# A change to a kernel

A Trainium2 kernel in Tile. Each change is traced through the code before it is run; then its result is given, and at the end why.

## The inputs

From the reference program:

~~~python
D_MODEL = 1024
BATCH = 1
SEQ = 1024
DEPTH = 1
D_INNER = 2 * D_MODEL
D_ATTN = D_INNER // 2
D_SSM = D_INNER - D_ATTN
SB_HEAD_DIM = 64
SB_HEADS = D_ATTN // SB_HEAD_DIM
SSM_HEAD_DIM = 64
SSM_HEADS = D_SSM // SSM_HEAD_DIM
SSM_GROUPS = 2
SSM_STATE = 128
CONV_WIDTH = 4
SSD_CHUNK = 128
Q_BLOCK = 128
NORM_EPS = 1e-6
D_XBC = D_SSM + 2 * SSM_GROUPS * SSM_STATE
D_PROJ = 4 * D_ATTN + D_XBC + SSM_HEADS + D_SSM
DT_MIN = 1e-3
DT_MAX = 1e-1
kernel_name = "hybrid_stickbreak_ssd_layer"
_drawn_inputs = setup_inputs
def setup_inputs(seed: int = 0) -> dict:
    key = jax.random.key(seed)
    ks = jax.random.split(key, 16)
    f = jnp.float32
    nrm = jax.random.normal
    x = nrm(ks[0], (BATCH, SEQ, D_MODEL), f)
    c = nrm(ks[1], (BATCH, D_MODEL), f)
    w_ada = nrm(ks[2], (DEPTH, D_MODEL, 3 * D_MODEL), f) * D_MODEL ** -0.5
    b_ada = 0.02 * nrm(ks[3], (DEPTH, 3 * D_MODEL), f)
    norm_in_gain = 1.0 + 0.1 * nrm(ks[4], (DEPTH, D_MODEL), f)
    w_in = nrm(ks[5], (DEPTH, D_MODEL, D_PROJ), f) * D_MODEL ** -0.5
    conv_w = nrm(ks[6], (DEPTH, CONV_WIDTH, D_XBC), f) * CONV_WIDTH ** -0.5
    conv_b = 0.02 * nrm(ks[7], (DEPTH, D_XBC), f)
    dt0 = jnp.exp(jax.random.uniform(ks[8], (DEPTH, SSM_HEADS), f, math.log(DT_MIN), math.log(DT_MAX)))
    dt_bias = dt0 + jnp.log(-jnp.expm1(-dt0))
    a_log = jnp.log(jax.random.uniform(ks[9], (DEPTH, SSM_HEADS), f, 1.0, 16.0))
    d_skip = 1.0 + 0.1 * nrm(ks[10], (DEPTH, SSM_HEADS), f)
    sb_norm_gain = 1.0 + 0.1 * nrm(ks[11], (DEPTH, D_ATTN), f)
    ssm_norm_gain = 1.0 + 0.1 * nrm(ks[12], (DEPTH, D_SSM), f)
    w_out = nrm(ks[13], (DEPTH, D_INNER, D_MODEL), f) * D_INNER ** -0.5
    norm_f_gain = 1.0 + 0.1 * nrm(ks[14], (D_MODEL,), f)
    return {"x": x, "c": c, "w_ada": w_ada, "b_ada": b_ada, "norm_in_gain": norm_in_gain,
            "w_in": w_in, "conv_w": conv_w, "conv_b": conv_b, "dt_bias": dt_bias,
            "a_log": a_log, "d_skip": d_skip, "sb_norm_gain": sb_norm_gain,
            "ssm_norm_gain": ssm_norm_gain, "w_out": w_out, "norm_f_gain": norm_f_gain}
def setup_inputs(seed=0):
    import zlib
    import numpy as np
    out = dict(_drawn_inputs(seed))
    spreads = {}
    factors = {'conv_b': 7.982, 'd_skip': 4.35}
    for name, (base, spread) in spreads.items():
        noise = np.random.default_rng([zlib.crc32(name.encode()), seed]).standard_normal(out[name].shape)
        drawn = base * np.exp(spread * noise) if base else spread * noise
        out[name] = jnp.asarray(drawn.astype(out[name].dtype))
    for name, factor in factors.items():
        out[name] = (out[name] * factor).astype(out[name].dtype)
    return out
~~~

## The kernel

This version passes the check below.

~~~python
from contextlib import ExitStack
import concourse.bass as bass
import concourse.tile as tile
from concourse import mybir
from concourse.masks import make_identity
from concourse._compat import with_exitstack
F32 = mybir.dt.float32
F32R = mybir.dt.float32r
AF = mybir.ActivationFunctionType
ALU = mybir.AluOpType
AX = mybir.AxisListType
P = 128
S = 1024
D = 1024
KT = 8
TB = 8
HALF = 512
DP = 6672
EPS = 1e-6
C_Q, C_K, C_V, C_Z, C_XBC, C_DT, C_ZS = 0, 1024, 2048, 3072, 4096, 5632, 5648
@with_exitstack
def hybrid_layer_kernel(
    ctx: ExitStack,
    tc: tile.TileContext,
    x: bass.AP,
    c: bass.AP,
    w_ada: bass.AP,
    b_ada: bass.AP,
    norm_in_gain: bass.AP,
    w_in: bass.AP,
    conv_w: bass.AP,
    conv_b: bass.AP,
    dt_bias: bass.AP,
    a_log: bass.AP,
    d_skip: bass.AP,
    sb_norm_gain: bass.AP,
    ssm_norm_gain: bass.AP,
    w_out: bass.AP,
    norm_f_gain: bass.AP,
    out: bass.AP,
):
    nc = tc.nc
    V, A, G, T, SP = nc.vector, nc.scalar, nc.gpsimd, nc.tensor, nc.sync
    cp = ctx.enter_context(tc.tile_pool(name="cp", bufs=1))
    hp = ctx.enter_context(tc.tile_pool(name="hp", bufs=1))
    wp = ctx.enter_context(tc.tile_pool(name="wp", bufs=2))
    sp = ctx.enter_context(tc.tile_pool(name="sp", bufs=2))
    dr = ctx.enter_context(tc.tile_pool(name="dr", bufs=1, space=bass.MemoryType.DRAM))
    pj = ctx.enter_context(tc.tile_pool(name="pj", bufs=3, space=bass.MemoryType.PSUM))
    pz = ctx.enter_context(tc.tile_pool(name="pz", bufs=2, space=bass.MemoryType.PSUM))
    pt = ctx.enter_context(tc.tile_pool(name="pt", bufs=2, space=bass.MemoryType.PSUM))
    pv = ctx.enter_context(tc.tile_pool(name="pv", bufs=1, space=bass.MemoryType.PSUM))
    uid = [0]
    def mk(pool, tag, shape, dtype=F32, bufs=None):
        uid[0] += 1
        kw = {} if bufs is None else {"bufs": bufs}
        return pool.tile(shape, dtype, tag=tag, name=f"{tag}_{uid[0]}", **kw)
    def const(name, shape, dtype=F32):
        return cp.tile(shape, dtype, tag=name, name=name)
    def big(dtype=F32):
        return mk(sp, "big", [P, S], dtype, bufs=8)
    def bank(pool, tag):
        return mk(pool, tag, [P, HALF])
    rows = mk(sp, "cbm", [P, 2, P], bufs=2)[:, 0, :]
    SP.dma_start(rows[0:8, :], c.rearrange("o (k p) -> (o k) p", p=P))
    SP.dma_start(rows[8:24, :], b_ada[:, 0:2048].rearrange("o (k p) -> (o k) p", p=P))
    SP.dma_start(rows[24:32, :], norm_in_gain.rearrange("o (k p) -> (o k) p", p=P))
    ident = const("ident", [P, P])
    make_identity(nc, ident)
    ones = const("ones", [P, P])
    G.memset(ones, 1.0)
    eps_t = const("eps_t", [P, 2])
    G.memset(eps_t[:, 0:1], EPS)
    G.memset(eps_t[:, 1:2], 4.0 * EPS)
    pr = bank(pv, "pv")
    T.transpose(pr[:, :32], rows[0:32, :], ident[0:32, 0:32])
    cols = const("cols", [P, P])
    V.tensor_copy(cols[:, 0:32], pr[:, :32])
    cact = const("cact", [P, 8])
    A.activation(cact, cols[:, 0:8], AF.Tanh, scale=0.5)
    V.scalar_tensor_tensor(cact, cact, 1.0, cols[:, 0:8], op0=ALU.add, op1=ALU.mult)
    V.tensor_scalar_mul(cact, cact, 0.5)
    def late_consts():
        tri = const("tri", [P, P])
        G.affine_select(out=tri, in_=ones, compare_op=ALU.is_ge, fill=0.0, base=0,
                        pattern=[[1, P]], channel_multiplier=-1)
        tmp4 = mk(sp, "st", [P, 4, P], bufs=2)
        trigt = tmp4[:, 0, :]
        G.affine_select(out=trigt, in_=ones, compare_op=ALU.is_gt, fill=0.0, base=0,
                        pattern=[[-1, P]], channel_multiplier=1)
        rowb = tmp4[:, 1, :]
        G.dma_start(rowb[0:48, :], conv_w.rearrange("o t (k p) -> (o t k) p", p=P))
        G.dma_start(rowb[48:60, :], conv_b.rearrange("o (k p) -> (o k) p", p=P))
        G.dma_start(rowb[60:68, :], sb_norm_gain.rearrange("o (k p) -> (o k) p", p=P))
        G.dma_start(rowb[68:76, :], ssm_norm_gain.rearrange("o (k p) -> (o k) p", p=P))
        dsk = const("dsk", [8, 2])
        G.dma_start(dsk, d_skip.rearrange("o (k e) -> (o k) e", e=2))
        dtb = const("dtb", [P, 16])
        G.dma_start(dtb, dt_bias.broadcast_to([P, 16]))
        alog = const("alog", [P, 16])
        G.dma_start(alog, a_log.broadcast_to([P, 16]))
        dsk_rows = tmp4[0:8, 2, :]
        V.tensor_copy(dsk_rows.rearrange("k (e r) -> k e r", e=2),
                      dsk.unsqueeze(2).broadcast_to([8, 2, 64]))
        pr = bank(pv, "pv")
        T.transpose(pr[:, :76], rowb[0:76, :], ident[0:76, 0:76])
        V.tensor_copy(cols[:, 32:108], pr[:, :76])
        pr = bank(pv, "pv")
        T.transpose(pr[:, :8], dsk_rows, ident[0:8, 0:8])
        dcol = const("dcol", [P, 8])
        V.tensor_copy(dcol, pr[:, :8])
        cw = const("cw", [P, 60])
        V.tensor_scalar_mul(cw, cols[:, 32:92], 0.5)
        aneg = const("aneg", [P, 16])
        A.activation(aneg, alog, AF.Exp)
        V.tensor_scalar_mul(aneg, aneg, -1.0)
        return tri, trigt, tmp4[:, 3, :], dtb, dcol, cw, aneg
    def run(gen):
        for _ in gen:
            pass
    def chain(*gens):
        for g_ in gens:
            yield from g_
    def weave(*parts, until_first=False):
        live = [[g_, tot, 0.0] for g_, tot in parts]
        head = live[0]
        while live if not until_first else head in live:
            it = min(live, key=lambda z: z[2] / z[1])
            try:
                it[2] += next(it[0])
            except StopIteration:
                live.remove(it)
    h_hi, h_lo = [None] * KT, [None] * KT
    def split_w(raw, hi_ap, lo_ap):
        A.copy(hi_ap, raw)
        G.tensor_tensor(lo_ap, raw, hi_ap.bitcast(F32), op=ALU.subtract)
    def wtile(dtype, tag):
        return mk(wp, tag, [P, S], dtype)
    last_w = [None]
    def load_f(col):
        raw = wtile(F32, "raw")
        last_w[0] = SP.dma_start(raw[:, :KT * P].rearrange("p (k f) -> p k f", f=P),
                                 w_in[0][:, col:col + P].rearrange("(k p) f -> p k f", p=P))
        return raw
    def split_f(raw):
        n = KT * P
        whi, wlo = wtile(F32R, "whi"), wtile(F32R, "wlo")
        split_w(raw[:, :n], whi[:, :n], wlo[:, :n])
        return whi, wlo
    def mm_f(ps, whi, wlo, k):
        ws = slice(k * P, (k + 1) * P)
        for n, (w, h) in enumerate(((whi, h_hi[k]), (whi, h_lo[k]), (wlo, h_hi[k]))):
            for b in range(2):
                T.matmul(ps[b], w[:, ws], h[:, b * HALF:(b + 1) * HALF],
                         start=(k == 0 and n == 0), stop=(k == KT - 1 and n == 2))
    def inproj_f(col, res):
        whi, wlo = split_f(load_f(col))
        ps = [bank(pj, "pj"), bank(pj, "pj")]
        for k in range(KT):
            mm_f(ps, whi, wlo, k)
            yield 1.3
        res.append(ps)
    def inproj_v(vc, with_dt, v_tiles, dt_raw):
        n = 272 if with_dt else 256
        wts = {}
        for k0, k1 in (((0, 3), (3, 6), (6, 8)) if with_dt else ((0, 4), (4, 8))):
            nk = k1 - k0
            if k0 < 6:
                raw, whi, wlo = wtile(F32, "raw"), wtile(F32R, "whi"), wtile(F32R, "wlo")
            else:
                raw, whi, wlo = big(), big(F32R), big(F32R)
            rv = raw[:, :nk * n].rearrange("p (k f) -> p k f", f=n)
            rs = slice(k0 * P, k1 * P)
            SP.dma_start(rv[:, :, :256], w_in[0][rs, C_V + vc * 256:C_V + (vc + 1) * 256]
                         .rearrange("(k p) f -> p k f", p=P))
            if with_dt:
                SP.dma_start(rv[:, :, 256:272], w_in[0][rs, C_DT:C_DT + 16]
                             .rearrange("(k p) f -> p k f", p=P))
            split_w(raw[:, :nk * n], whi[:, :nk * n], wlo[:, :nk * n])
            for k in range(k0, k1):
                wts[k] = (whi, wlo, slice((k - k0) * n, (k - k0 + 1) * n))
        for i in range(TB):
            ps = bank(pj, "pj")
            ts_ = slice(i * P, (i + 1) * P)
            for k in range(KT):
                whi, wlo, ws = wts[k]
                T.matmul(ps[:, :n], h_hi[k][:, ts_], whi[:, ws], start=(k == 0), stop=False)
                T.matmul(ps[:, :n], h_hi[k][:, ts_], wlo[:, ws], start=False, stop=False)
                T.matmul(ps[:, :n], h_lo[k][:, ts_], whi[:, ws], start=False, stop=(k == KT - 1))
            for j in range(2):
                A.copy(v_tiles[j][:, i * P:(i + 1) * P], ps[:, j * P:(j + 1) * P])
            if with_dt:
                V.tensor_tensor(dt_raw[:, i, :], ps[:, 256:272], dtb, op=ALU.add)
            yield 2.6
    def v_alloc():
        return [mk(sp, "v", [P, S], bufs=3) for _ in range(2)]
    xt = []
    ssq = const("ssq", [P, TB])
    rstd = const("rstd", [P, TB])
    for i in range(TB):
        t = big()
        SP.dma_start(t, x[0, i * P:(i + 1) * P, :])
        xt.append(t)
    def aw_tile(k, s):
        n = 2 * k + s
        if n < 8:
            tag = f"h{'hl'[s]}{7 - k}"
            return hp.tile([P, KT, P], F32, tag=tag, name=f"aw{n}")
        tag, bufs = (("bc", 4), ("v", 3), ("bc", 4), ("v", 3), ("bc", 4), ("v", 3), ("bc", 4), ("be", 3))[n - 8]
        return mk(sp, tag, [P, KT, P], bufs=bufs)
    aws = []
    first = []
    for k in range(KT):
        pair = []
        for s in range(2):
            aw = aw_tile(k, s)
            SP.dma_start(aw, w_ada[0][:, s * D + k * P:s * D + (k + 1) * P]
                         .rearrange("(k p) f -> p k f", p=P))
            pair.append(aw)
        aws.append(pair)
        if k < 2:
            first.append(load_f(C_XBC + (10 if k == 0 else 8) * P))
    for i in range(TB):
        junk = mk(sp, "om", [P, 1028], bufs=2)
        A.activation(junk[:, :S], xt[i], AF.Square, accum_out=ssq[:, i:i + 1])
        A.activation(rstd[:, i:i + 1], ssq[:, i:i + 1], AF.Sqrt, scale=1.0 / D, bias=eps_t[:, 0:1])
        V.reciprocal(rstd[:, i:i + 1], rstd[:, i:i + 1])
        V.tensor_scalar_mul(xt[i], xt[i], rstd[:, i:i + 1])
    shc = const("shc", [P, 8])
    gsc = const("gsc", [P, 8])
    for n in range(2):
        whi, wlo = mk(sp, "sq", [P, S], F32R, bufs=2), mk(sp, "be", [P, S], F32R, bufs=3)
        split_w(first[n], whi, wlo)
        first[n] = (whi, wlo)
    ps_c = [bank(pj, "pj"), bank(pj, "pj")]
    ps_b = [bank(pj, "pj"), bank(pz, "pz")]
    def modulate(k):
        pa = bank(pv, "pv")
        for kk in range(KT):
            T.matmul(pa[:, 1:2], aws[k][1][:, kk, :], cact[:, kk:kk + 1],
                     start=(kk == 0), stop=(kk == KT - 1))
        acc = mk(sp, "cd", [P, P], bufs=2)
        V.tensor_scalar_mul(acc, aws[k][0][:, 0, :], cact[:, 0:1])
        for kk in range(1, KT):
            V.scalar_tensor_tensor(acc, aws[k][0][:, kk, :], cact[:, kk:kk + 1], acc,
                                   op0=ALU.mult, op1=ALU.add)
        T.matmul(pa[:, 0:1], acc, ones[:, 0:1], start=True, stop=True)
        V.tensor_tensor(shc[:, k:k + 1], pa[:, 0:1], cols[:, 8 + k:9 + k], op=ALU.add)
        V.tensor_tensor(gsc[:, k:k + 1], pa[:, 1:2], cols[:, 16 + k:17 + k], op=ALU.add)
        V.tensor_scalar(gsc[:, k:k + 1], gsc[:, k:k + 1], 1.0, cols[:, 24 + k:25 + k],
                        op0=ALU.add, op1=ALU.mult)
        hh = hp.tile([P, S], F32R, tag=f"hh{k}", name=f"hh{k}")
        hl = hp.tile([P, S], F32R, tag=f"hl{k}", name=f"hl{k}")
        hf = mk(sp, "at", [P, S], bufs=2)
        for hb in range(2):
            ptt = bank(pt, "pt")
            for q in range(4):
                i = hb * 4 + q
                T.transpose(ptt[:, q * P:(q + 1) * P], xt[i][:, k * P:(k + 1) * P], ident)
            sl = slice(hb * HALF, (hb + 1) * HALF)
            A.activation(hf[:, sl], ptt, AF.Identity, scale=gsc[:, k:k + 1], bias=shc[:, k:k + 1])
        V.tensor_copy(hh, hf)
        V.tensor_tensor(hl[:, :HALF], hf[:, :HALF], hh[:, :HALF].bitcast(F32), op=ALU.subtract)
        G.tensor_tensor(hl[:, HALF:], hf[:, HALF:], hh[:, HALF:].bitcast(F32), op=ALU.subtract)
        h_hi[k], h_lo[k] = hh, hl
    modulate(0)
    for k in range(KT):
        if k + 1 < KT:
            modulate(k + 1)
        mm_f(ps_c, *first[0], k)
        mm_f(ps_b, *first[1], k)
    tri, trigt, acT, dtb, dcol, cw, aneg = late_consts()
    def conv_post(j, ps, dst):
        u = mk(sp, "om", [P, 1028], bufs=2)
        G.memset(u[:, 0:3], 0.0)
        for b in range(2):
            A.copy(u[:, 3 + b * HALF:3 + (b + 1) * HALF], ps[b])
        V.tensor_scalar(dst, u[:, 3:3 + S], cw[:, 36 + j:37 + j], cw[:, 48 + j:49 + j],
                        op0=ALU.mult, op1=ALU.add)
        for tap in range(2, -1, -1):
            V.scalar_tensor_tensor(dst, u[:, tap:tap + S], cw[:, 12 * tap + j:12 * tap + j + 1],
                                   dst, op0=ALU.mult, op1=ALU.add)
        th = mk(sp, "th", [P, S], bufs=1)
        A.activation(th, dst, AF.Tanh)
        V.scalar_tensor_tensor(dst, th, 1.0, dst, op0=ALU.add, op1=ALU.mult)
    def conv_tile(j, dst):
        res = []
        yield from inproj_f(C_XBC + j * P, res)
        conv_post(j, res[0], dst)
    u_d = dr.tile([KT, P, S], F32, tag="u_d", name="u_d")
    y_d = dr.tile([KT, P, S], F32, tag="y_d", name="y_d")
    sq_s = mk(sp, "sq", [P, S], bufs=2)
    xs = [None] * 8
    Cg, Bg = [None, None], [None, None]
    Cg[0] = mk(sp, "bc", [P, S], bufs=4)
    Bg[0] = mk(sp, "bc", [P, S], bufs=4)
    conv_post(10, ps_c, Cg[0])
    conv_post(8, ps_b, Bg[0])
    v_cur = v_alloc()
    tmp3 = mk(sp, "st", [P, 4, P], bufs=2)
    dt_raw = tmp3[:, 3, :].rearrange("p (i h) -> p i h", h=16)
    run(inproj_v(0, True, v_cur, dt_raw))
    def xs_tiles(js):
        for j in js:
            xs[j] = big()
            yield from conv_tile(j, xs[j])
    def bc_tiles(g):
        Cg[g] = mk(sp, "bc", [P, S], bufs=4)
        yield from conv_tile(10 + g, Cg[g])
        Bg[g] = mk(sp, "bc", [P, S], bufs=4)
        yield from conv_tile(8 + g, Bg[g])
    dt_f = dt_raw.rearrange("p i h -> p (i h)")
    ex = tmp3[:, 0, :]
    V.scalar_tensor_tensor(ex, dt_f, -1.0, dt_f, op0=ALU.mult, op1=ALU.min)
    A.activation(ex, ex, AF.Exp)
    den = tmp3[:, 1, :]
    V.tensor_scalar_add(den, ex, 2.0)
    V.reciprocal(den, den)
    V.tensor_tensor(ex, ex, den, op=ALU.mult)
    usq = den
    V.tensor_tensor(usq, ex, ex, op=ALU.mult)
    ser = tmp3[:, 2, :]
    NT = 10
    V.tensor_scalar(ser, usq, 1.0 / (2 * NT + 1), 1.0 / (2 * NT - 1), op0=ALU.mult, op1=ALU.add)
    for n in range(NT - 2, -1, -1):
        V.tensor_tensor(ser, ser, usq, op=ALU.mult)
        V.tensor_scalar_add(ser, ser, 1.0 / (2 * n + 1))
    V.tensor_tensor(ser, ser, ex, op=ALU.mult)
    dt_t = const("dt_t", [P, TB, 16])
    dt_tf = dt_t.rearrange("p i h -> p (i h)")
    V.tensor_scalar(dt_tf, dt_f, 0.0, None, op0=ALU.max)
    V.scalar_tensor_tensor(dt_tf, ser, 2.0, dt_tf, op0=ALU.mult, op1=ALU.add)
    ld = tmp3[:, 1, :].rearrange("p (i h) -> p i h", h=16)
    ldf = ld.rearrange("p i h -> p (i h)")
    V.tensor_tensor(ld, dt_t, aneg.unsqueeze(1).broadcast_to([P, TB, 16]), op=ALU.mult)
    pr = bank(pt, "pt")
    T.matmul(pr[:, 0:P], tri, ldf, start=True, stop=True)
    T.matmul(pr[:, P:2 * P], trigt, ldf, start=True, stop=True)
    T.matmul(pr[:, 2 * P:3 * P], ldf, tri, start=True, stop=True)
    acum = const("acum", [P, TB, 16])
    V.tensor_copy(acum.rearrange("p i h -> p (i h)"), pr[:, 0:P])
    dte = const("dte", [P, TB, 16])
    A.activation(dte.rearrange("p i h -> p (i h)"), pr[:, P:2 * P], AF.Exp)
    V.tensor_copy(acT, pr[:, 2 * P:3 * P])
    acT_d = dr.tile([P, P], F32, tag="acT_d", name="acT_d")
    A.dma_start(acT_d, acT)
    run(xs_tiles(range(0, 4)))
    def ssd_group(g):
        Ct, Bt = Cg[g], Bg[g]
        st = None
        hs = slice(8 * g, 8 * g + 8)
        for ch in range(TB):
            ts_ = slice(ch * P, (ch + 1) * P)
            abc = mk(sp, "be", [P, 8, P], bufs=3)
            r0 = ch * 16 + 8 * g
            A.dma_start(abc, acT_d[r0:r0 + 8, :].unsqueeze(0).broadcast_to([P, 8, P]))
            m = mk(sp, "at", [P, 8, P], bufs=2)
            for h in range(8):
                V.tensor_scalar(m[:, h, :], abc[:, h, :], acum[:, ch, 8 * g + h:8 * g + h + 1], 0.0,
                                op0=ALU.subtract, op1=ALU.min)
            A.activation(m, m, AF.Exp)
            A.activation(abc, abc, AF.Exp)
            cd = mk(sp, "cdy", [P, 8], bufs=2)
            V.tensor_copy(cd, abc[:, :, P - 1])
            pc = bank(pt, "pt")
            T.matmul(pc[:, 0:P], Bt[:, ts_], Ct[:, ts_], start=True, stop=True)
            T.transpose(pc[:, P:2 * P], Bt[:, ts_], ident)
            cbm = mk(sp, "cbm", [P, 2, P], bufs=2)
            V.tensor_tensor(cbm[:, 0, :], pc[:, 0:P], tri, op=ALU.mult)
            V.tensor_copy(cbm[:, 1, :], pc[:, P:2 * P])
            V.tensor_tensor(m, m, cbm[:, 0:1, :].broadcast_to([P, 8, P]), op=ALU.mult)
            px = bank(pt, "pt")
            for j in range(4):
                T.transpose(px[:, j * P:(j + 1) * P], xs[4 * g + j][:, ts_], ident)
            xd = mk(sp, "yo", [P, 2, 8, 64], bufs=2)
            V.tensor_tensor(xd[:, 0], px.rearrange("p (h r) -> p h r", r=64),
                            dt_t[:, ch, hs].unsqueeze(2).broadcast_to([P, 8, 64]), op=ALU.mult)
            py = bank(pz, "pz")
            if ch > 0:
                G.tensor_tensor(abc, abc, Ct[:, ts_].unsqueeze(1).broadcast_to([P, 8, P]), op=ALU.mult)
            for j in range(4):
                for e in range(2):
                    h = 2 * j + e
                    po = py[64 * e:64 * e + 64, j * P:(j + 1) * P]
                    T.matmul(po, xd[:, 0, h, :], m[:, h, :], start=True, stop=(ch == 0))
                if ch > 0:
                    for e in range(2):
                        h = 2 * j + e
                        po = py[64 * e:64 * e + 64, j * P:(j + 1) * P]
                        T.matmul(po, st[:, h, :], abc[:, h, :], start=False, stop=True)
            for j in range(4):
                jj = 4 * g + j
                V.scalar_tensor_tensor(xs[jj][:, ts_], xs[jj][:, ts_], dcol[:, jj:jj + 1],
                                       py[:, j * P:(j + 1) * P], op0=ALU.mult, op1=ALU.add)
            if ch < TB - 1:
                G.tensor_tensor(xd[:, 1], xd[:, 0],
                                dte[:, ch, hs].unsqueeze(2).broadcast_to([P, 8, 64]), op=ALU.mult)
                pst = bank(pv, "pv")
                T.matmul(pst, cbm[:, 1, :], xd[:, 1].rearrange("p h r -> p (h r)"), start=True, stop=True)
                nst = mk(sp, "st", [P, 8, 64], bufs=2)
                psv = pst.rearrange("p (h r) -> p h r", r=64)
                if ch == 0:
                    V.tensor_copy(nst, psv)
                else:
                    V.tensor_tensor(nst, st, cd.unsqueeze(2).broadcast_to([P, 8, 64]), op=ALU.mult)
                    V.tensor_tensor(nst, nst, psv, op=ALU.add)
                st = nst
            yield 3.4
    def gate_ssm(j):
        res = []
        yield from inproj_f(C_ZS + j * P, res)
        ps = res[0]
        th = mk(sp, "th", [P, S], bufs=1)
        for b in range(2):
            sl = slice(b * HALF, (b + 1) * HALF)
            A.activation(th[:, sl], ps[b], AF.Tanh, scale=0.5)
            V.scalar_tensor_tensor(th[:, sl], th[:, sl], 1.0, ps[b], op0=ALU.add, op1=ALU.mult)
        V.tensor_tensor(xs[j], xs[j], th, op=ALU.mult)
        SP.dma_start(u_d[j], xs[j])
        if j == 0:
            A.activation(sq_s, xs[j], AF.Square)
        else:
            sq = mk(sp, "om", [P, 1028], bufs=2)
            A.activation(sq[:, :S], xs[j], AF.Square)
            G.tensor_tensor(sq_s, sq_s, sq[:, :S], op=ALU.add)
    def row_rstd(sq, eps_i, name):
        pr_ = bank(pt, "pt")
        for i in range(TB):
            T.matmul(pr_[:, i:i + 1], sq[:, i * P:(i + 1) * P], ones[:, 0:1], start=True, stop=True)
        r = const(name, [P, TB])
        A.activation(r, pr_[:, 0:TB], AF.Sqrt, scale=1.0 / D, bias=eps_t[:, eps_i:eps_i + 1])
        V.reciprocal(r, r)
        return r
    sq_a_box = []
    def chunks(w):
        if w <= 512:
            return [(0, max(w, 256))]
        if w == 640:
            return [(0, 384), (384, 256)]
        return [(0, 512), (512, w - 512)] if w != 768 else [(0, 512), (512, 256)]
    def qk(p, box):
        qs, k1 = [None, None], [None, None]
        res = []
        yield from inproj_f(C_Q + p * P, res)
        ps = res.pop()
        for e in range(2):
            qs[e] = big(F32R)
        for b in range(2):
            sl = slice(b * HALF, (b + 1) * HALF)
            for e in range(2):
                lo, hi = 64 * e, 64 * e + 64
                ol, oh = 64 * (1 - e), 64 * (1 - e) + 64
                A.copy(qs[e][lo:hi, sl], ps[b][lo:hi, :])
                V.tensor_tensor(qs[e][ol:oh, sl], ps[b][lo:hi, :], qs[e][lo:hi, sl].bitcast(F32),
                                op=ALU.subtract)
        yield from inproj_f(C_K + p * P, res)
        ps = res.pop()
        k2 = mk(sp, "bc", [P, S], F32R, bufs=4)
        for e in range(2):
            k1[e] = big(F32R)
        for b in range(2):
            sl = slice(b * HALF, (b + 1) * HALF)
            for e in range(2):
                lo, hi = 64 * e, 64 * e + 64
                ol, oh = 64 * (1 - e), 64 * (1 - e) + 64
                A.copy(k1[e][lo:hi, sl], ps[b][lo:hi, :])
                V.tensor_copy(k1[e][ol:oh, sl], ps[b][lo:hi, :])
                V.tensor_tensor(k2[lo:hi, sl], ps[b][lo:hi, :], k1[e][lo:hi, sl].bitcast(F32),
                                op=ALU.subtract)
        box[p] = (qs, k1, k2)
    zgs = {}
    def zgate(p):
        res = []
        yield from inproj_f(C_Z + p * P, res)
        ps = res.pop()
        zg = mk(sp, "bc", [P, S], bufs=4)
        for b in range(2):
            sl = slice(b * HALF, (b + 1) * HALF)
            A.activation(zg[:, sl], ps[b], AF.Tanh, scale=0.5)
            V.scalar_tensor_tensor(zg[:, sl], zg[:, sl], 1.0, ps[b], op0=ALU.add, op1=ALU.mult)
        V.tensor_scalar(zg, zg, cols[:, 92 + p:93 + p], 0.5, op0=ALU.mult, op1=ALU.mult)
        zgs[p] = zg
    def attn_block(pav, qs, k1, k2, v_t, i, q):
        W = (i + 1) * P
        ats = []
        for e in range(2):
            lo, hi = 64 * e, 64 * e + 64
            be = mk(sp, "be", [P, S], bufs=3)
            om = mk(sp, "om", [P, 1028], bufs=2)
            G.memset(om[:, W:W + 1], 1.0)
            for (c0, cw_) in chunks(W):
                pzt = bank(pz, "pz")
                T.matmul(pzt[:, :cw_], qs[e][:, i * P:(i + 1) * P], k1[e][:, c0:c0 + cw_],
                         start=True, stop=False)
                T.matmul(pzt[:, :cw_], qs[e][lo:hi, i * P:(i + 1) * P], k2[lo:hi, c0:c0 + cw_],
                         start=False, stop=True)
                use = min(cw_, W - c0)
                A.activation(be[:, c0:c0 + use], pzt[:, :use], AF.Sigmoid, scale=0.125)
                A.activation(om[:, c0:c0 + use], pzt[:, :use], AF.Sigmoid, scale=-0.125)
            G.affine_select(out=be[:, W - P:W], in_=be[:, W - P:W], compare_op=ALU.is_gt,
                            fill=0.0, base=0, pattern=[[-1, P]], channel_multiplier=1)
            G.affine_select(out=om[:, W - P:W], in_=om[:, W - P:W], compare_op=ALU.is_gt,
                            fill=1.0, base=0, pattern=[[-1, P]], channel_multiplier=1)
            omr = om[:, 0:W][:, ::-1]
            V.tensor_tensor_scan(omr, omr, omr, 1.0, op0=ALU.mult, op1=ALU.bypass)
            V.tensor_tensor(be[:, :W], be[:, :W], om[:, 1:W + 1], op=ALU.mult)
            at = mk(sp, "at", [P, S], bufs=2)
            for j0 in range(0, i + 1, 4):
                j1 = min(i + 1, j0 + 4)
                ptt = bank(pt, "pt")
                for j in range(j0, j1):
                    T.transpose(ptt[:, (j - j0) * P:(j - j0 + 1) * P], be[:, j * P:(j + 1) * P], ident)
                if e == 0:
                    A.copy(at[:, j0 * P:j1 * P], ptt[:, :(j1 - j0) * P])
                else:
                    V.tensor_copy(at[:, j0 * P:j1 * P], ptt[:, :(j1 - j0) * P])
            ats.append(at)
            yield 0.35 * (i + 1)
        for j in range(i + 1):
            for e in range(2):
                T.matmul(pav[64 * e:64 * e + 64, q * P:(q + 1) * P],
                         v_t[:, j * P + 64 * e:j * P + 64 * e + 64],
                         ats[e][:, j * P:(j + 1) * P], start=(j == 0), stop=(j == i))
        yield 0.001
    def attn(p, box, v_t, late=False):
        qs, k1, k2 = box.pop(p)
        yo = mk(sp, "yo", [P, S], bufs=2)
        if p == 0:
            sq_a_box.append(mk(sp, "sq", [P, S], bufs=2))
        sq_a = sq_a_box[0]
        for hb in (1, 0):
            pav = bank(pv, "pv")
            for q in (3, 2, 1, 0):
                yield from attn_block(pav, qs, k1, k2, v_t, 4 * hb + q, q)
            sl = slice(hb * HALF, (hb + 1) * HALF)
            if p == 0:
                A.activation(sq_a[:, sl], pav, AF.Square)
            else:
                sq = mk(sp, "th", [P, S], bufs=1)
                A.activation(sq[:, sl], pav, AF.Square)
                G.tensor_tensor(sq_a[:, sl], sq_a[:, sl], sq[:, sl], op=ALU.add)
            if late:
                A.copy(yo[:, sl], pav)
            else:
                V.tensor_tensor(yo[:, sl], pav, zgs[p][:, sl], op=ALU.mult)
        if late:
            yos[p] = yo
        else:
            SP.dma_start(y_d[p], yo)
    yos = {}
    def gate_late(p):
        yield from zgate(p)
        V.tensor_tensor(yos[p], yos[p], zgs[p], op=ALU.mult)
        SP.dma_start(y_d[p], yos[p])
    row = {}
    def gate_row():
        gate_b = mk(sp, "sq", [P, S], bufs=2)
        for k in range(KT):
            gw = wtile(F32, "raw")
            SP.dma_start(gw[:, :D], w_ada[0][k * P:(k + 1) * P, 2048:3072])
            if k == 0:
                V.tensor_scalar_mul(gate_b, gw[:, :D], cact[:, 0:1])
            else:
                V.scalar_tensor_tensor(gate_b, gw[:, :D], cact[:, k:k + 1], gate_b,
                                       op0=ALU.mult, op1=ALU.add)
            yield 0.3
        gw = wtile(F32, "raw")
        SP.dma_start(gw[0:1, :D], b_ada[:, 2048:3072])
        V.tensor_tensor(gate_b[0:1, :], gate_b[0:1, :], gw[0:1, :D], op=ALU.add)
        for b in range(2):
            sl = slice(b * HALF, (b + 1) * HALF)
            pg = bank(pj, "pj")
            T.matmul(pg, ones, gate_b[:, sl], start=True, stop=True)
            V.tensor_copy(gate_b[:, sl], pg)
        yield 1.7
        row["gate"] = gate_b
    def load_wout(base, hi_t, lo_t, tags=("raw",)):
        for k in range(KT):
            raw = wtile(F32, tags[k % len(tags)])
            SP.dma_start(raw[:, :D], w_out[0][base + k * P:base + (k + 1) * P, :])
            A.copy(hi_t[k], raw[:, :D])
            (G if k % 2 else V).tensor_tensor(lo_t[k], raw[:, :D], hi_t[k].bitcast(F32), op=ALU.subtract)
    def load_y(src, i, gain):
        yr = mk(sp, "bc", [P, KT, P], bufs=4)
        V.tensor_copy(yr[:, 0, 0:1], mark)
        SP.dma_start(yr, src[:, :, i * P:(i + 1) * P].rearrange("k p t -> p k t"))
        if gain is not None:
            G.tensor_tensor(yr, yr, cols[:, gain:gain + 8].unsqueeze(2).broadcast_to([P, KT, P]), op=ALU.mult)
        yh = wtile(F32R, "whi")[:, :S]
        yl = wtile(F32R, "wlo")[:, :S]
        yf = yr.rearrange("p k t -> p (k t)")
        A.copy(yh, yf)
        V.tensor_tensor(yl, yf, yh.bitcast(F32), op=ALU.subtract)
        return yh, yl
    def outproj(yh, yl, w_h, w_l, res):
        ps = [bank(pj, "pj"), bank(pj, "pj")]
        for k in range(KT):
            ks = slice(k * P, (k + 1) * P)
            for n, (y, w) in enumerate(((yh, w_h[k]), (yh, w_l[k]), (yl, w_h[k]))):
                for b in range(2):
                    T.matmul(ps[b], y[:, ks], w[:, b * HALF:(b + 1) * HALF],
                             start=(k == 0 and n == 0), stop=(k == KT - 1 and n == 2))
            yield 1.3
        res.append(ps)
    t2_d = dr.tile([TB, P, D], F32, tag="t2_d", name="t2_d")
    mark = const("mark", [P, 1])
    def out_ssm():
        V.tensor_copy(mark, zgs[7][:, 0:1])
        wo_h = [hp.tile([P, S], F32R, tag=f"hh{k}", name=f"woh{k}") for k in range(KT)]
        wo_l = [hp.tile([P, S], F32R, tag=f"hl{k}", name=f"wol{k}") for k in range(KT)]
        with tc.issue_after(last_w[0].ins):
            load_wout(1024, wo_h, wo_l, ("raw", "whi", "wlo"))
        for i in range(TB):
            with tc.issue_after(last_w[0].ins):
                yh, yl = load_y(u_d, i, 100)
            res = []
            yield from outproj(yh, yl, wo_h, wo_l, res)
            ps = res[0]
            t2 = mk(sp, "bc", [P, S], bufs=4)
            V.tensor_copy(t2[:, 0:1], mark)
            with tc.issue_after(last_w[0].ins):
                SP.dma_start(t2, x[0, i * P:(i + 1) * P, :])
            t3 = mk(sp, "th", [P, S], bufs=1)
            for b in range(2):
                sl = slice(b * HALF, (b + 1) * HALF)
                V.scalar_tensor_tensor(t3[:, sl], ps[b], r_s[:, i:i + 1], row["gate"][:, sl],
                                       op0=ALU.mult, op1=ALU.mult)
            G.tensor_tensor(t2, t2, t3, op=ALU.add)
            SP.dma_start(t2_d[i], t2)
    weave((ssd_group(0), 27.0), (chain(bc_tiles(1), xs_tiles(range(4, 8))), 62.0))
    box = {}
    weave((ssd_group(1), 27.0), (chain(*[gate_ssm(j) for j in range(4)], qk(0, box)), 63.0))
    weave((attn(0, box, v_cur[0]), 25.0),
          (chain(zgate(0), *[gate_ssm(j) for j in range(4, 8)], qk(1, box)), 73.0))
    r_s = row_rstd(sq_s, 1, "r_s")
    for p in range(1, 7):
        v_here = v_cur[p % 2]
        parts, tot = ([zgate(p)], 31.0) if p < 6 else ([], 21.0)
        if p % 2 == 1:
            v_cur = v_alloc()
            parts.append(inproj_v((p + 1) // 2, False, v_cur, None))
            tot += 21.0
        if p == 2:
            parts.append(gate_row())
            tot += 4.0
        parts.append(qk(p + 1, box))
        weave((attn(p, box, v_here, p == 6), 25.0), (chain(*parts), tot))
    tail = chain(gate_late(6), zgate(7), out_ssm())
    weave((attn(7, box, v_cur[1]), 55.0), (tail, 104.0), until_first=True)
    r_a = row_rstd(sq_a_box[0], 0, "r_a")
    gf_b = mk(sp, "v", [P, S], bufs=3)
    SP.dma_start(gf_b, norm_f_gain.unsqueeze(0).broadcast_to([P, D]))
    slots = [("big", 8)] * 8 + [("v", 3)] * 2 + [("be", 3)] * 3 + [("at", 2)] * 2 + [("sq", 2)]
    wa = [mk(sp, t_, [P, S], F32R, bufs=n_) for t_, n_ in slots]
    for w_ in wa[10:]:
        V.tensor_copy(w_[:, 0:2], r_a[:, 0:2])
    wa_h, wa_l = wa[0::2], wa[1::2]
    with tc.issue_after(last_w[0].ins):
        load_wout(0, wa_h, wa_l)
    run(tail)
    fs = const("fs", [P, TB])
    for i in range(TB):
        yh, yl = load_y(y_d, i, None)
        res = []
        run(outproj(yh, yl, wa_h, wa_l, res))
        ps = res[0]
        t2 = mk(sp, "om", [P, 1028], bufs=2)[:, :S]
        V.tensor_copy(t2[:, 0:1], r_a[:, i:i + 1])
        SP.dma_start(t2, t2_d[i])
        r = mk(sp, "yo", [P, S], bufs=2)
        for b in range(2):
            sl = slice(b * HALF, (b + 1) * HALF)
            V.scalar_tensor_tensor(r[:, sl], ps[b], r_a[:, i:i + 1], row["gate"][:, sl],
                                   op0=ALU.mult, op1=ALU.mult)
        V.tensor_tensor(r, r, t2, op=ALU.add)
        sq = mk(sp, "th", [P, S], bufs=1)
        A.activation(sq, r, AF.Square, accum_out=fs[:, i:i + 1])
        A.activation(fs[:, i:i + 1], fs[:, i:i + 1], AF.Sqrt, scale=1.0 / D, bias=eps_t[:, 0:1])
        V.reciprocal(fs[:, i:i + 1], fs[:, i:i + 1])
        V.scalar_tensor_tensor(r, r, fs[:, i:i + 1], gf_b, op0=ALU.mult, op1=ALU.mult)
        SP.dma_start(out[0, i * P:(i + 1) * P, :], r)
_INS = ["x", "c", "w_ada", "b_ada", "norm_in_gain", "w_in", "conv_w", "conv_b", "dt_bias", "a_log",
        "d_skip", "sb_norm_gain", "ssm_norm_gain", "w_out", "norm_f_gain"]
_OUTS = [((1, S, D), "float32")]
def kernel(**inputs):
    import numpy as _np
    import concourse.bacc as _bacc
    import concourse.tile as _tile
    from concourse import mybir as _mybir
    from concourse.bass_utils import run_bass_kernel_spmd as _run
    nc = _bacc.Bacc("TRN2", target_bir_lowering=False, num_devices=1)
    arrays, args = {}, []
    for name in _INS:
        a = _np.ascontiguousarray(inputs[name])
        arrays[f"in_{name}_dram"] = a
        args.append(nc.dram_tensor(f"in_{name}_dram", a.shape, _mybir.dt.from_np(a.dtype), kind="ExternalInput").ap())
    for i, (shape, dtype) in enumerate(_OUTS):
        dt = _mybir.dt.from_np(_np.dtype(dtype))
        args.append(nc.dram_tensor(f"out_{i}_dram", shape, dt, kind="ExternalOutput").ap())
    with _tile.TileContext(nc, schedule_with_timeline_sim=True) as tc:
        hybrid_layer_kernel(tc, *args)
    r = _run(nc, [arrays], core_ids=[0])
    got = tuple(r.results[0][f"out_{i}_dram"] for i in range(len(_OUTS)))
    return got[0]
~~~

## The check

Each version is built for the chip and then run in the instruction-level simulator with its race detector on. The run must end, and the outputs must be finite and agree with the reference within bounds. A version can fail by a data race, a semaphore race, a deadlock, NaN or inf, wrong values, a read of memory that it has not written, or a refusal by the build. The simulator fills memory that was never written with NaN and refuses most reads of bytes that still belong to an earlier tile. Tile gives a tile its slot at its first write; tiles of one tag take their slots in the order in which the code first writes them, while other ready work may be reordered; a deadlock over slots is found when the kernel is built.

## Change 1, to the kernel above

~~~diff
--- before.py
+++ after.py
@@ -581,8 +581,11 @@
             A.copy(hi_t[k], raw[:, :D])
             (G if k % 2 else V).tensor_tensor(lo_t[k], raw[:, :D], hi_t[k].bitcast(F32), op=ALU.subtract)
     def load_y(src, i, gain):
-        yr = mk(sp, "bc", [P, KT, P], bufs=4)
-        V.tensor_copy(yr[:, 0, 0:1], mark)
+        if gain is not None and i < 3:
+            yr = mk(sp, "big", [P, KT, P], bufs=8)
+        else:
+            yr = mk(sp, "bc", [P, KT, P], bufs=4)
+        V.tensor_copy(yr[:, 0, 0:1], marks[0 if gain is not None else 6])
         SP.dma_start(yr, src[:, :, i * P:(i + 1) * P].rearrange("k p t -> p k t"))
         if gain is not None:
             G.tensor_tensor(yr, yr, cols[:, gain:gain + 8].unsqueeze(2).broadcast_to([P, KT, P]), op=ALU.mult)
@@ -603,9 +606,9 @@
             yield 1.3
         res.append(ps)
     t2_d = dr.tile([TB, P, D], F32, tag="t2_d", name="t2_d")
-    mark = const("mark", [P, 1])
+    marks = {n: const(f"mark{n}", [P, 1]) for n in (0, 2, 6)}
     def out_ssm():
-        V.tensor_copy(mark, zgs[7][:, 0:1])
+        V.tensor_copy(marks[0], zgs[7][:, 0:1])
         wo_h = [hp.tile([P, S], F32R, tag=f"hh{k}", name=f"woh{k}") for k in range(KT)]
         wo_l = [hp.tile([P, S], F32R, tag=f"hl{k}", name=f"wol{k}") for k in range(KT)]
         with tc.issue_after(last_w[0].ins):
@@ -616,8 +619,8 @@
             res = []
             yield from outproj(yh, yl, wo_h, wo_l, res)
             ps = res[0]
-            t2 = mk(sp, "bc", [P, S], bufs=4)
-            V.tensor_copy(t2[:, 0:1], mark)
+            t2 = big() if i < 3 else mk(sp, "bc", [P, S], bufs=4)
+            V.tensor_copy(t2[:, 0:1], marks[0])
             with tc.issue_after(last_w[0].ins):
                 SP.dma_start(t2, x[0, i * P:(i + 1) * P, :])
             t3 = mk(sp, "th", [P, S], bufs=1)
@@ -625,6 +628,8 @@
                 sl = slice(b * HALF, (b + 1) * HALF)
                 V.scalar_tensor_tensor(t3[:, sl], ps[b], r_s[:, i:i + 1], row["gate"][:, sl],
                                        op0=ALU.mult, op1=ALU.mult)
+            if i in (2, 6):
+                V.tensor_copy(marks[i], t3[:, 0:1])
             G.tensor_tensor(t2, t2, t3, op=ALU.add)
             SP.dma_start(t2_d[i], t2)
     weave((ssd_group(0), 27.0), (chain(bc_tiles(1), xs_tiles(range(4, 8))), 62.0))
@@ -652,8 +657,9 @@
     SP.dma_start(gf_b, norm_f_gain.unsqueeze(0).broadcast_to([P, D]))
     slots = [("big", 8)] * 8 + [("v", 3)] * 2 + [("be", 3)] * 3 + [("at", 2)] * 2 + [("sq", 2)]
     wa = [mk(sp, t_, [P, S], F32R, bufs=n_) for t_, n_ in slots]
-    for w_ in wa[10:]:
-        V.tensor_copy(w_[:, 0:2], r_a[:, 0:2])
+    for w_ in wa:
+        V.tensor_copy(w_[:, 0:1], r_a[:, 0:1])
+        V.tensor_copy(w_[:, 1:2], marks[2])
     wa_h, wa_l = wa[0::2], wa[1::2]
     with tc.issue_after(last_w[0].ins):
         load_wout(0, wa_h, wa_l)
~~~

### Trace

1. The diff, hunk by hunk.
- `load_y`: for `gain is not None and i < 3`, `yr` moves from tag `bc` (4 slots) to `big` (8 slots). The first-write column comes from `marks[0]` or `marks[6]`.
- Constants: one `mark` becomes three `[P, 1]` tiles: mark0, mark2 and mark6.
- Top of `out_ssm`: `zgs[7][:, 0:1]` goes into `marks[0]`.
- `out_ssm`, `t2`: for i < 3 it takes `big()`, otherwise `bc`.
- `out_ssm`, after the two `t3` halves: `marks[i]` is written for i = 2 and 6.
- `wa` loop: all 16 tiles get column 0 from `r_a` and column 1 from `marks[2]`. Before, only `wa[10:]` was touched.

2. Shapes and engines. `big`, `bc` and `[P, KT, P]` are all 4096 bytes per partition. The new copies are `[P, 1]` SBUF to SBUF on VectorE; the `wa` destinations are F32R, as in the old two-column copy. Nothing here touches PSUM. Legal.

3. Space, in bytes per partition, with 32-byte padding.
- hp 16 x 4096 = 65536; wp 6 x 4096 = 24576; sum 90112.
- sp: big 32768, cbm 2048, st 4096, be 12288, at 8192, om 8256, th 4096, yo 8192, bc 16384, v 12288, sq 8192, cd 1024, cdy 64; sum 117888. Running total 208000.
- cp before: seven 512-byte tiles 3584, cw 256, dtb/alog/aneg 192, and twelve 32-byte tiles (eps_t, cact, dsk, dcol, ssq, rstd, shc, gsc, r_s, r_a, fs, mark) 384; sum 4416. Total 212416.
- The change adds 64, giving 212480. The Trainium skill's SBUF page gives about 208 KiB usable, which is 212992. It fits with a few hundred bytes to spare.

4. Who writes each mark before its first read? `marks[0]` is written at the head of `out_ssm`, before the first `load_y(u_d, ...)`. `marks[6]` is read only by `load_y(y_d, i, None)`, after `run(tail)` has gone through i = 6. Both close. `marks[2]` is written at the end of iteration 2 of `out_ssm` and read in the `wa` loop, which the code reaches before `run(tail)`. Whether iteration 2 is complete by then depends on where `weave(..., until_first=True)` stops.

5. The head's yields. `attn(7)` visits i = 7, 6, 5, 4 and then 3, 2, 1, 0. Each block yields 0.35(i+1) twice and 0.001 once. The sum is 0.7 x 36 + 0.008 = 25.208. Over the divisor 55 this is 0.45833. The head's StopIteration comes on the next call after that, when its ratio is the smaller one.

6. The tail's yields. The divisor is 104, so the tail is stepped until it passes 0.45833 x 104 = 47.67. Each step is 1.3: 36 steps give 46.8 and 37 give 48.1. The weave therefore ends with 37 tail steps taken.
- `gate_late(6)`: steps 1 to 8, from `inproj_f`.
- `zgate(7)`: steps 9 to 16.
- `out_ssm` i = 0: steps 17 to 24.
- i = 1: steps 25 to 32.
- i = 2: steps 33 to 37, so `outproj` is suspended at its fifth yield, k = 4.
The margin is wide: completing iteration 2 needs a step after the 40th (52.0), three steps beyond the 37.

7. What iteration 2 has emitted at that point. `load_y(u_d, 2, 100)` ran, so yr2 is already a `big` tile. `t2 = big() if i < 3` has not run, nor have the `t3` products, `V.tensor_copy(marks[i], t3[:, 0:1])` and `SP.dma_start(t2_d[i], t2)`. They are emitted later, by `run(tail)`.

8. The read of `marks[2]`. `V.tensor_copy(w_[:, 1:2], marks[2])` is emitted 16 times before any write of mark2. A tile gets its slot at its first write, so these reads name a tile with no slot, while the write that would give it one comes later in the code and must respect the earlier readers. Is the read harmless because `load_wout` overwrites column 1? The value is indeed overwritten, so no NaN would reach the output, but the read still has no producer. This is a real fault by itself.

9. The `big` slots, in first-write order. Attention 7 holds four (two `qs`, two `k1`), allocated by `qk(7)`; attention 6's four are released when it ends. The tail then writes yr0, t2_0, yr1, t2_1, yr2. All of these release through reads already emitted: yr by the split, t2 by the store to `t2_d`. Then `slots = [("big", 8)] * 8` writes eight `big` tiles, which between them occupy every slot of the tag. Those can be obtained once attention 7 and the five tail tiles finish.

10. Then `run(tail)` resumes iteration 2, and `t2 = big()` is first written by `V.tensor_copy(t2[:, 0:1], marks[0])`, after the eight `wa` tiles in code order. It needs one of the eight `wa` tiles to be released. Their last readers are the matmuls of `outproj(yh, yl, wa_h, wa_l, res)` at i = 7 of the final loop.

11. Could those matmuls run ahead of iteration 2's tail, with the scheduler reordering? The final loop at i = 2 reads `SP.dma_start(t2, t2_d[i])`, and `t2_d[2]` is stored by the stuck tail iteration from that very t2_2. Without it `V.tensor_tensor(r, r, t2, op=ALU.add)` does not run, so `r` (`yo`, 2 slots) is not released. Later `ps` pairs come from `pj` with 3 banks and are released by the products into `r`. The final loop therefore cannot reach i = 7. `load_y(y_d, 0, None)` also reads `marks[6]`, written only in tail iteration 6, after the blocked one. The cycle is t2_2 waits for a `wa` slot, `wa` waits for the final matmuls, and the final matmuls wait for tail iterations 2 to 6. No order of ready work breaks it.

12. Did the old code avoid this? There `t2` was always `bc` and the eight `big` tiles of `wa` competed with no later `big` tile, so the suspended generator was harmless.

13. The other places. From i = 3 `yr` and `t2` use `bc` with four slots, released each iteration by the split and the store. The `marks[6]` copy reads a fully written `t3` column before the next `th` tile is written. The remaining `wa` tags (`v`, `be`, `at`, `sq`) have no later tail users. These close.

14. Weighing. Two faults come from one cause: the weave leaves the tail at 37 of the 41 calls needed to get past iteration 2. The read of mark2 before its write is certain in code order, and could be named as an unwritten read if it were reported alone. The slot cycle over `big` is certain on every schedule and is found at the build, before any simulated read. The late write of mark2 also leaves its 16 readers ahead of their only writer. The forecast is a deadlock at build, with the unwritten read as the runner-up.

Verdict before the run: it deadlocks (chance of passing: 3 in 100).

### Result

The version deadlocked.

~~~text
DeadlockException: Deadlock detected!
Tile big_1488_9591 (needed by I-9592, InstTensorCopy from kernel.py::623) is waiting for a slot of tag 'big' of pool 'sp' (bufs=8); all of that tag's slots are held by big_1464_9493, big_1465_9494, big_1466_9495, big_1467_9496, big_1468_9497, big_1469_9498, big_1470_9499, big_1471_9500.
Tile om_1546_10129 (needed by I-10130, InstTensorCopy from kernel.py::674) is waiting for a slot of tag 'om' of pool 'sp' (bufs=2); all of that tag's slots are held by om_1530_9989, om_1538_10059.
Tile th_1496_9661 (needed by I-9662, InstTensorScalarPtr from kernel.py::629) is waiting for a slot of tag 'th' of pool 'sp' (bufs=1); all of that tag's slots are held by th_1489_9594.
Tile pj_1501_9675 (needed by I-9677, InstMatmult from kernel.py::604) is waiting for a slot of tag 'pj' of pool 'pj' (bufs=3); all of that tag's slots are held by pj_1493_9608, pj_1494_9609, pj_1500_9674.
Tile bc_1516_9856 (needed by I-9857, InstTensorCopy from kernel.py::623) is waiting for a slot of tag 'bc' of pool 'sp' (bufs=4); all of that tag's slots are held by bc_1495_9658, bc_1502_9724, bc_1509_9790, bc_1511_9798.
Tile whi_1512_9802 (needed by I-9804, InstTensorCopy from kernel.py::595) is waiting for a slot of tag 'whi' of pool 'wp' (bufs=2); all of that tag's slots are held by whi_1498_9670, whi_1505_9736.
If the tiles on a line above must be live at the same time, raise bufs= for their tag or give some of them another tag.
  line 706, in kernel: with _tile.TileContext(nc, schedule_with_timeline_sim=True) as tc:
~~~

## Trying a fix

Steps 6 to 11 found it: big_1488, first written at line 623, is `t2` of iteration 2; its slots are held by big_1464 to big_1471, the eight `big` tiles of `wa`. The repair here is to emit iteration 2's end before the `wa` writes, which also settles step 8's early read.

~~~diff
--- before.py
+++ after.py
@@ -654,4 +654,6 @@
     weave((attn(7, box, v_cur[1]), 55.0), (tail, 104.0), until_first=True)
     r_a = row_rstd(sq_a_box[0], 0, "r_a")
+    for _ in range(4):
+        next(tail)
     gf_b = mk(sp, "v", [P, S], bufs=3)
     SP.dma_start(gf_b, norm_f_gain.unsqueeze(0).broadcast_to([P, D]))
~~~

Thirty-seven tail steps precede the loop; three more reach iteration 2's last yield, and the fourth call emits `t2`, mark2 and the store, then enters iteration 3. From there `yr` and `t2` use `bc`, so no `big` tile follows `wa`, and mark2 has its writer first. Space stays at 212480 bytes. The risks are a miscounted step and a wait that the first deadlock hid; earlier emission of four steps adds no tile and should be harmless. Chance of passing: 88 in 100.

The patched version passed the check.

The run confirms that the four `next(tail)` calls close the cycle and leave no second fault that the check finds; the patched version was not run on a chip. The patch cures the fault for the check and takes back no line of the change. The count in `range(4)` rests on the present yields and the divisors 55.0 and 104.0: four is the fewest calls that finish iteration 2 from the 37th step, so a change of a divisor or a yield calls for a recount or a test of progress.

## Why change 1 failed

The deciding rule is the stated slot rule: tiles of one tag are first written in code order. A suspended generator's later `big` tile therefore queues behind tiles that fill the whole tag, and these cannot be released while their readers need what that generator has yet to store.

Before the change, `out_ssm` took its `yr` and `t2` from `bc`, so no `big` tile came after those of `wa`, and the single `mark` was written at the head of `out_ssm`, ahead of its readers.

On a chip. The build stops while the instructions are being ordered, so no program exists and nothing reaches a chip.

The trace in hindsight. The verdict was right. Steps 6, 7, 9, 10 and 11 decided it: the stop at 37 yields, the `t2` not yet emitted, the eight `big` tiles, and the final loop's need for `t2_d[2]`.

Step 6's "three steps beyond the 37" counts to the 40th yield; iteration 2 ends in call 41, four beyond, as step 14's "41 calls" has it.

Step 8's second fault, `marks[2]` read 16 times before its write, is in the printed code, but the message does not report it, so its own effect was not seen in a run. The patched version lacks it, because call 41 emits that write first. Step 3's total of 212480 bytes is consistent with the patched version passing the build, since the patch adds no tile.

To carry over. When a tile inside a generator is moved to a tag that later code fills completely, count the yields up to the point where the generator is suspended. A tile of that tag that the generator emits only after that code is safe if one of the tiles that fill the tag can be released without anything the generator has yet to do; otherwise emit it first, give it another tag or raise `bufs=`. The write of any mark that the code in between reads must come before that read in any case.
